# A change to a kernel

A Trainium2 kernel in Tile. Each change is traced through the code before it is run; then its result is given, and at the end why.

## The reference

~~~python
import math
import jax, jax.numpy as jnp
from jax import lax
import numpy as np
D_MODEL = 1024
BATCH = 1
SEQ = 512
DEPTH = 1
N_HEADS = 8
HEAD_DIM = 64
V_DIM = 2 * HEAD_DIM
QK_WIDTH = N_HEADS * 2 * HEAD_DIM
ATTN_WIDTH = N_HEADS * V_DIM
LRU_WIDTH = D_MODEL
LRU_BLOCKS = 8
LRU_BLOCK = LRU_WIDTH // LRU_BLOCKS
CONV_WIDTH = 4
LRU_C = 8.0
D_FF = 4 * D_MODEL
N_BUCKETS = 32
MAX_DISTANCE = 128
Q_BLOCK = 128
EPS = 1e-6
IN_WIDTH = 3 * QK_WIDTH // 2 * 0 + QK_WIDTH + QK_WIDTH + ATTN_WIDTH + 2 * LRU_WIDTH + 2 * D_MODEL
kernel_name = 'hybrid_diffattn_rglru_gated_block'
def rmsnorm(x, g):
    x32 = x.astype(jnp.float32)
    y = x32 * lax.rsqrt(jnp.mean(jnp.square(x32), axis=-1, keepdims=True) + EPS)
    return (y * g.astype(jnp.float32)).astype(x.dtype)
def rel_bucket(n):
    max_exact = N_BUCKETS // 2
    n = jnp.maximum(n, 0)
    nf = jnp.maximum(n, 1).astype(jnp.float32)
    large = max_exact + (jnp.log(nf / max_exact) / math.log(MAX_DISTANCE / max_exact)
                         * (N_BUCKETS - max_exact)).astype(jnp.int32)
    large = jnp.minimum(large, N_BUCKETS - 1)
    return jnp.where(n < max_exact, n, large)
def diff_attention(q, k, v, q_g, k_g, rel_bias, lam, subln_g, lambda_init):
    B, S = q.shape[0], q.shape[1]
    q = rmsnorm(q, q_g)
    k = rmsnorm(k, k_g)
    nb = S // Q_BLOCK
    qb = jnp.transpose(q.reshape(B, nb, Q_BLOCK, N_HEADS, 2, HEAD_DIM), (1, 0, 2, 3, 4, 5))
    k_pos = jnp.arange(S, dtype=jnp.int32)
    scale = HEAD_DIM ** -0.5
    bias_tab = rel_bias.astype(jnp.float32)
    def one_block(args):
        q_blk, blk = args
        q_pos = blk * Q_BLOCK + jnp.arange(Q_BLOCK, dtype=jnp.int32)
        rel = q_pos[:, None] - k_pos[None, :]
        bias = jnp.transpose(bias_tab[rel_bucket(rel)], (2, 0, 1))
        logits = jnp.einsum('bqhcd,bkhcd->bhcqk', q_blk, k).astype(jnp.float32) * scale
        logits = logits + bias[None, :, None]
        logits = jnp.where(rel >= 0, logits, -jnp.inf)
        p = jax.nn.softmax(logits, axis=-1)
        attn = p[:, :, 0] - lam * p[:, :, 1]
        return jnp.einsum('bhqk,bkhe->bqhe', attn.astype(v.dtype), v)
    out = lax.map(one_block, (qb, jnp.arange(nb, dtype=jnp.int32)))
    out = jnp.transpose(out, (1, 0, 2, 3, 4)).reshape(B, S, N_HEADS, V_DIM)
    out = rmsnorm(out, subln_g) * (1.0 - lambda_init)
    return out.reshape(B, S, ATTN_WIDTH)
def rg_lru_branch(xr, gr, conv_w, conv_b, w_a, b_a, w_x, b_x, lru_lambda):
    B, S, W = xr.shape
    gate = jax.nn.gelu(gr)
    xpad = jnp.pad(xr, ((0, 0), (CONV_WIDTH - 1, 0), (0, 0)))
    xc = conv_b
    for tap in range(CONV_WIDTH):
        xc = xc + xpad[:, tap:tap + S] * conv_w[tap]
    xblk = xc.reshape(B, S, LRU_BLOCKS, LRU_BLOCK)
    r = jax.nn.sigmoid(jnp.einsum('bsne,nef->bsnf', xblk, w_a) + b_a).reshape(B, S, W)
    i = jax.nn.sigmoid(jnp.einsum('bsne,nef->bsnf', xblk, w_x) + b_x).reshape(B, S, W)
    log_a = -LRU_C * r.astype(jnp.float32) * jax.nn.softplus(-lru_lambda.astype(jnp.float32))
    a = jnp.exp(log_a)
    mult = jnp.sqrt(-jnp.expm1(2.0 * log_a))
    b = mult * (i * xc).astype(jnp.float32)
    def combine(c1, c2):
        a1, b1 = c1
        a2, b2 = c2
        return a1 * a2, a2 * b1 + b2
    _, h = lax.associative_scan(combine, (a, b), axis=1)
    return (h.astype(xr.dtype)) * gate
def setup_inputs(seed: int = 0) -> dict:
    key = jax.random.key(seed)
    ks = jax.random.split(key, 24)
    f32 = jnp.float32
    nrm = lambda k, shape, scale: jax.random.normal(k, shape, f32) * scale
    gain = lambda k, shape: 1.0 + 0.05 * jax.random.normal(k, shape, f32)
    x = jax.random.normal(ks[0], (BATCH, SEQ, D_MODEL), f32)
    u = jax.random.uniform(ks[15], (DEPTH, LRU_WIDTH), f32, minval=0.9, maxval=0.999)
    a0 = u ** (1.0 / LRU_C)
    lru_lambda = jnp.log(a0) - jnp.log1p(-a0)
    return {
        'x': x,
        'norm_mix_g': gain(ks[1], (DEPTH, D_MODEL)),
        'w_in': nrm(ks[2], (DEPTH, D_MODEL, IN_WIDTH), D_MODEL ** -0.5),
        'q_norm_g': gain(ks[3], (DEPTH, HEAD_DIM)),
        'k_norm_g': gain(ks[4], (DEPTH, HEAD_DIM)),
        'lambda_q1': nrm(ks[5], (DEPTH, HEAD_DIM), 0.1),
        'lambda_k1': nrm(ks[6], (DEPTH, HEAD_DIM), 0.1),
        'lambda_q2': nrm(ks[7], (DEPTH, HEAD_DIM), 0.1),
        'lambda_k2': nrm(ks[8], (DEPTH, HEAD_DIM), 0.1),
        'subln_g': gain(ks[9], (DEPTH, V_DIM)),
        'conv_w': nrm(ks[10], (DEPTH, CONV_WIDTH, LRU_WIDTH), CONV_WIDTH ** -0.5),
        'conv_b': nrm(ks[11], (DEPTH, LRU_WIDTH), 0.02),
        'w_rg_a': nrm(ks[12], (DEPTH, LRU_BLOCKS, LRU_BLOCK, LRU_BLOCK), LRU_BLOCK ** -0.5),
        'b_rg_a': nrm(ks[13], (DEPTH, LRU_BLOCKS, LRU_BLOCK), 0.02),
        'w_rg_x': nrm(ks[14], (DEPTH, LRU_BLOCKS, LRU_BLOCK, LRU_BLOCK), LRU_BLOCK ** -0.5),
        'b_rg_x': nrm(ks[16], (DEPTH, LRU_BLOCKS, LRU_BLOCK), 0.02),
        'lru_lambda': lru_lambda,
        'w_proj_attn': nrm(ks[17], (DEPTH, ATTN_WIDTH, D_MODEL), ATTN_WIDTH ** -0.5),
        'w_proj_rnn': nrm(ks[18], (DEPTH, LRU_WIDTH, D_MODEL), LRU_WIDTH ** -0.5),
        'w_out': nrm(ks[19], (DEPTH, D_MODEL, D_MODEL), D_MODEL ** -0.5),
        'norm_mlp_g': gain(ks[20], (DEPTH, D_MODEL)),
        'w_up': nrm(ks[21], (DEPTH, D_MODEL, D_FF), D_MODEL ** -0.5),
        'w_down': nrm(ks[22], (DEPTH, D_FF, D_MODEL), D_FF ** -0.5),
        'rel_bias': nrm(ks[23], (N_BUCKETS, N_HEADS), 0.5),
    }
def reference(x, norm_mix_g, w_in, q_norm_g, k_norm_g, lambda_q1, lambda_k1, lambda_q2, lambda_k2,
              subln_g, conv_w, conv_b, w_rg_a, b_rg_a, w_rg_x, b_rg_x, lru_lambda,
              w_proj_attn, w_proj_rnn, w_out, norm_mlp_g, w_up, w_down, rel_bias):
    B, S, _ = x.shape
    offs = np.cumsum([QK_WIDTH, QK_WIDTH, ATTN_WIDTH, LRU_WIDTH, LRU_WIDTH, D_MODEL]).tolist()
    for l in range(DEPTH):
        lambda_init = 0.8 - 0.6 * math.exp(-0.3 * l)
        h = rmsnorm(x, norm_mix_g[l])
        proj = jnp.einsum('bsd,de->bse', h, w_in[l])
        q, k, v, xr, gr, g_attn, g_rnn = jnp.split(proj, offs, axis=-1)
        q = q.reshape(B, S, N_HEADS, 2, HEAD_DIM)
        k = k.reshape(B, S, N_HEADS, 2, HEAD_DIM)
        v = v.reshape(B, S, N_HEADS, V_DIM)
        lam = (jnp.exp(jnp.sum(lambda_q1[l].astype(jnp.float32) * lambda_k1[l].astype(jnp.float32)))
               - jnp.exp(jnp.sum(lambda_q2[l].astype(jnp.float32) * lambda_k2[l].astype(jnp.float32)))
               + lambda_init)
        attn_out = diff_attention(q, k, v, q_norm_g[l], k_norm_g[l], rel_bias, lam, subln_g[l], lambda_init)
        rnn_out = rg_lru_branch(xr, gr, conv_w[l], conv_b[l], w_rg_a[l], b_rg_a[l],
                                w_rg_x[l], b_rg_x[l], lru_lambda[l])
        y_attn = jnp.einsum('bse,ed->bsd', attn_out, w_proj_attn[l])
        y_rnn = jnp.einsum('bse,ed->bsd', rnn_out, w_proj_rnn[l])
        merged = jax.nn.sigmoid(g_attn) * y_attn + jax.nn.sigmoid(g_rnn) * y_rnn
        x = x + jnp.einsum('bsd,de->bse', merged, w_out[l])
        h2 = rmsnorm(x, norm_mlp_g[l])
        up = jnp.square(jax.nn.relu(jnp.einsum('bsd,df->bsf', h2, w_up[l])))
        x = x + jnp.einsum('bsf,fd->bsd', up, w_down[l])
    return x
_drawn_inputs = setup_inputs
def setup_inputs(seed=0):
    import zlib
    import numpy as np
    out = dict(_drawn_inputs(seed))
    spreads = {}
    factors = {'k_norm_g': 2.701, 'lambda_q1': 64.0, 'lambda_k2': 3.396, 'b_rg_a': 64.0, 'b_rg_x': 39.255}
    for name, (base, spread) in spreads.items():
        noise = np.random.default_rng([zlib.crc32(name.encode()), seed]).standard_normal(out[name].shape)
        drawn = base * np.exp(spread * noise) if base else spread * noise
        out[name] = __import__('jax').numpy.asarray(drawn.astype(out[name].dtype))
    for name, factor in factors.items():
        out[name] = (out[name] * factor).astype(out[name].dtype)
    return out
~~~

## The kernel

This version passes the check below. Parts that the changes do not touch are left out, as marked.

~~~python
# ... lines 1 to 4 stand in the diff
import concourse.tile as tile
from concourse import mybir
from concourse.masks import make_identity
from concourse._compat import with_exitstack
F32 = mybir.dt.float32
F32R = mybir.dt.float32r
I32 = mybir.dt.int32
AF = mybir.ActivationFunctionType
ALU = mybir.AluOpType
AX = mybir.AxisListType
ORDER = mybir.DependencyInfo(mybir.DependencyClass.NoSync, mybir.DependencyReason.DATA)
P = 128
S = 512
DM = 1024
NT = S // P
KT = DM // P
NH = 8
DFF = 4096
EPS = 1e-6
# ... lines 24 to 30 left out
def tile_block(ctx: ExitStack, tc: tile.TileContext, x, w_in, w_rga, w_rgx, w_pa, w_pr, w_o,
# ... lines 32 to 35 left out
    wp = ctx.enter_context(tc.tile_pool(name="wp", bufs=3))
    hp = ctx.enter_context(tc.tile_pool(name="hp", bufs=1))
    sm = ctx.enter_context(tc.tile_pool(name="sm", bufs=4))
# ... lines 39 to 44 left out
    nb = {"acc": 3, "at": 5}
    last = {}
    class InOrder:
        def __init__(self, engine):
            self.engine = engine
        def __getattr__(self, op):
            f = getattr(self.engine, op)
            def go(*a, **k):
                ins = f(*a, **k)
                i = ins.ins if hasattr(ins, "ins") else ins
                if self.engine in last:
                    tc.add_manual_dep(i, last[self.engine], ORDER, reason="order")
                last[self.engine] = i.name
                return ins
            return go
    V, A, G, T = InOrder(nc.vector), InOrder(nc.scalar), InOrder(nc.gpsimd), nc.tensor
    def psum(tag):
        return pp.tile([P, 512], F32, tag=tag, name=tag, bufs=nb[tag])
# ... lines 63 to 66 left out
    class Weights:
        def __init__(self, ahead, raws):
            self.reqs, self.raw, self.units, self.shift = [], [], [], []
# ... lines 70 to 75 left out
        def fetch(self):
            while len(self.raw) < min(len(self.reqs), len(self.units) + self.raws):
                src, a = self.reqs[len(self.raw)]
                raw = wp.tile([P, a, 1024 // a], F32, tag="wraw", name="wraw", bufs=2)
                nc.sync.dma_start(raw, src.rearrange("p (k c) -> p k c", k=a))
                self.raw.append(raw)
        def cast(self, late=None):
            assert slots[0] > 0
# ... lines 84 to 86 left out
            raw, a = self.raw[n], self.reqs[n][1]
            hi, lo = weight_pair(self.shift[n])
            A.copy(hi, raw)
            self.units.append((hi, lo))
            def rest():
                V.tensor_tensor(out=lo, in0=raw, in1=hi.bitcast(F32), op=ALU.subtract)
                self.raw[n] = None
                self.fetch()
            if late is None:
                rest()
# ... lines 97 to 101 left out
        def get(self):
            if len(self.units) == self.pos:
                self.cast()
            self.pos += 1
            return self.units[self.pos - 1]
        def free(self):
# ... lines 108 to 112 left out
    def split(hi, lo, src, scale=None):
# ... lines 114 to 119 left out
    def cols_proj(ws, acts, done, by_col=False, nu=2):
        kn = 4 * nu
        going.append(1)
        if by_col:
            us, ps = [ws.get() for _ in range(nu)], []
# ... lines 125 to 140 left out
        ps = [psum("acc"), psum("acc")]
# ... lines 142 to 160 left out
    def fill_in(filler, amount):
        owed[0] += amount
        while owed[0] > 0:
            got = next(filler, None)
# ... lines 165 to 179 left out
        V.tensor_scalar(out=t, in0=ss, scalar1=1.0 / n, scalar2=EPS, op0=ALU.mult, op1=ALU.add)
# ... lines 181 to 184 left out
            self.b = hp.tile([P, 2 * S + 48], F32R, tag="tail", name="tail")[:, :2 * S].rearrange("p (k s) -> p k s", s=S)
# ... lines 186 to 208 left out
    OQ, OK_, OV, OX, OG, OGA, OGR = (j * DM for j in range(7))
# ... lines 210 to 233 left out
    summed = [{p: dp.tile([P, 1024], F32, name=f"up{n}{p}") for p in ("M5", "M7", "M6", "M4")} for n in range(2, 8, 2)]
    def weight_sums(behind):
        t = stg.tile([P, 1024], F32, name="sum")
# ... lines 237 to 249 left out
    def gate_out(dst, j, ps, rb=None):
        u = unit("gate", F32)
        for c in range(2):
            src = ps[c]
            if rb is not None:
                src = u[:, c, :]
# ... lines 256 to 258 left out
    with tc.tile_pool(name="p1", bufs=1) as p1:
# ... lines 260 to 265 left out
        ssq = p1.tile([P, S], F32, name="ssq")
# ... lines 267 to 286 left out
        ps = [[psum("at"), psum("at")] for z in range(2)]
# ... lines 288 to 301 left out
        def two(k, zs=(0, 1)):
            for z in zs:
                for c in range(2):
                    w = ws[z][k // 4]
                    cs = slice(c * P, (c + 1) * P)
                    mm3(ps[z][c], (w[0][:, k % 4, cs], w[1][:, k % 4, cs]), (hu[0][:, k, :], hu[1][:, k, :]), k == 0, k == KT - 1)
# ... lines 308 to 315 left out
        late = []
# ... lines 317 to 340 left out
    V.tensor_scalar(out=qg, in0=smt[:, C_QG:C_QG + 1], scalar1=0.125, scalar2=None, op0=ALU.mult)
    kg = smt[:, C_KG:C_KG + 1]
    sg = cp.tile([P, 1], F32, name="sg")
    V.tensor_scalar(out=sg, in0=smt[:, C_SG:C_SG + 1], scalar1=1.0 - LAMBDA_INIT, scalar2=None, op0=ALU.mult)
    hb = cp.tile([P, 16], F32, name="hb")
    V.tensor_scalar(out=hb, in0=smt[:, C_BA:C_BA + 16], scalar1=0.5, scalar2=None, op0=ALU.mult)
# ... lines 347 to 352 left out
    wk = es_at.enter_context(tc.tile_pool(name="wk", bufs=1, reuse_waits="tile"))
    t2 = {n: wk.tile([P, 2], F32, name=n) for n in ("ls", "le")}
# ... lines 355 to 358 left out
    def toep_in(h):
        toep[h] = wk.tile([P, S], F32, tag="toep", name="toep", bufs=2)
        t0 = trep[h][0:1, :]
# ... lines 362 to 374 left out
    def bias_table():
# ... lines 376 to 386 left out
        for (c0, n), o in zip(parts, ohs):
            ps = psum("at")
# ... lines 389 to 402 left out
        V.tensor_tensor(out=pv, in0=lv[:, :, 0, :], in1=lv[:, :, 1, :], op=ALU.mult)
        ls, le = t2["ls"], t2["le"]
        V.tensor_reduce(out=ls, in_=pv, axis=AX.X, op=ALU.add)
        A.activation(le, ls, AF.Exp)
        V.scalar_tensor_tensor(out=lneg, in0=le[:, 1:2], scalar=-LAMBDA_INIT, in1=le[:, 0:1], op0=ALU.add, op1=ALU.subtract)
    def softplus():
        lam = smt[:, C_LM:C_LM + KT]
        ab, e, den, s, s2, po, tmp, mx = t8
        V.tensor_scalar(out=mx, in0=lam, scalar1=-1.0, scalar2=0.0, op0=ALU.mult, op1=ALU.max)
        V.memset(po, 1.0 / 17.0)
        A.activation(ab, lam, AF.Abs)
        A.activation(e, ab, AF.Exp, scale=-1.0)
        yield
        V.tensor_scalar(out=den, in0=e, scalar1=2.0, scalar2=None, op0=ALU.add)
# ... lines 417 to 419 left out
        V.tensor_tensor(out=s, in0=e, in1=tmp, op=ALU.mult)
        yield
        V.tensor_tensor(out=s2, in0=s, in1=s, op=ALU.mult)
# ... lines 423 to 428 left out
        V.tensor_tensor(out=tmp, in0=po, in1=s, op=ALU.mult)
        yield
        V.scalar_tensor_tensor(out=den, in0=tmp, scalar=2.0, in1=mx, op0=ALU.mult, op1=ALU.add)
        yield
        V.tensor_scalar(out=sp[:, 0, :], in0=den, scalar1=-4.0, scalar2=None, op0=ALU.mult)
        V.tensor_scalar(out=sp[:, 1, :], in0=den, scalar1=2.0, scalar2=None, op0=ALU.mult)
        yield
    def qkv_pair(j, qk, v):
# ... lines 437 to 455 left out
        def turn(qi, qn, gsc, hh):
            ps = psum("at")
# ... lines 458 to 479 left out
        banks = {o: [] for o in (OQ, OK_, OV)}
        qn = {o: [] for o in (OQ, OK_)}
        pend, half = [], []
        for o, qi, gsc in ((OK_, 1, kg), (OQ, 0, qg), (OV, None, None)):
            for t, cost in enumerate(proj(o, banks[o])):
                half.append(None)
                ready = half.pop(0) if len(half) > 2 else None
# ... lines 487 to 506 left out
    def attention(fills, qks, vs, pads):
# ... lines 508 to 537 left out
        def soft_b(s):
# ... lines 539 to 543 left out
            r2 = sm.tile([P, 1], F32, tag="r2", name="r2")
# ... lines 545 to 547 left out
        def turn(s):
# ... lines 549 to 580 left out
        def post_b(h):
            of, sq = st["of", h]
            ps = psum("at")
# ... lines 584 to 604 left out
        def at(step, f, *a):
# ... lines 606 to 642 left out
    def rnn_chunk(j, rp):
# ... lines 644 to 653 left out
        def conv(px):
# ... lines 655 to 667 left out
            def tail():
# ... lines 669 to 688 left out
        def gates(cs):
            for c in cs:
                t = 2 * j + c
                th = []
                for z in range(2):
                    ps = psum("at")
# ... lines 695 to 746 left out
    def y_rnn(mh):
        act = lambda k: (R[k][:, 0, :], R[k][:, 1, :])
        firsts = []
        for j in range(4):
# ... lines 751 to 762 left out
            if j == 1:
                ps = [[psum("acc"), psum("acc")] for _ in firsts]
# ... lines 765 to 792 left out
    with tc.tile_pool(name="rp", bufs=1, reuse_waits="tile") as rp:
# ... lines 794 to 796 left out
        def tick(cost):
# ... lines 798 to 802 left out
            while side and spare[0] > 0:
                spare[0] -= 1
                side.pop(0)()
# ... lines 806 to 808 left out
        for j in range(4):
            conv, gelu, gates, lru = rnn_chunk(j, rp)
            for n, cost in enumerate(cols_proj(wb, h_act, keep.append)):
                if pend and n == 2:
                    pend[0]((0,))
                if pend and n == 4:
                    pend[0]((1,))
                    side.extend(pend[1]())
                    pend = None
                tick(cost)
            side[:0] = conv(keep.pop())
            for cost in cols_proj(wb, h_act, keep.append):
                tick(cost)
            side.extend(gelu(keep.pop()))
# ... lines 823 to 827 left out
        side.extend(pend[1]())
        wa.ahead = 2
        while side:
# ... lines 831 to 837 left out
    nb = {"acc": 8}
    fin = ctx.enter_context(tc.tile_pool(name="fin", bufs=1, reuse_waits="tile"))
# ... lines 840 to 842 left out
    x2 = fin.tile([P, KT, S], F32, name="x2")
    for k in range(0, KT, 2):
        nc.sync.dma_start(x2[:, k:k + 2, :], x[:, k * S:(k + 2) * S].rearrange("p (k s) -> p k s", s=S))
    r2 = fin.tile([P, S], F32, name="r2")
    scratch = fin.tile([P, 4, S], F32, tag="us1", name="scratch")
    V.tensor_copy(onesr, ones)
    ssq = scratch[:, 1, :]
    owing, late = [], []
    def hi_part(dst, src):
        A.copy(dst[:, 0], src)
    def lo_part(dst, src):
        V.tensor_tensor(out=dst[:, 1], in0=src, in1=dst[:, 0].bitcast(F32), op=ALU.subtract)
    def sums_to(fs, a21, a11, a22, a12):
        for m, (x, y, op) in enumerate(((a21, a22, ALU.subtract), (fs[:, 0], a11, ALU.subtract), (a11, a21, ALU.subtract), (a12, fs[:, 1], ALU.add))):
            V.tensor_tensor(out=fs[:, m], in0=x, in1=y, op=op)
    def merged(j):
        def done(ps):
            q = [fin.tile([P, 2, 256], F32, tag=f"q{j % 2 * 2 + c}", name="q") for c in range(2)]
            d = h2[:, :, j]
            for c in range(2):
                t = 2 * j + c
                V.tensor_tensor(out=x2[:, t, :], in0=ps[c], in1=x2[:, t, :], op=ALU.add)
                A.activation(q[c], x2[:, t, :].rearrange("p (u s) -> p u s", u=2), AF.Copy, scale=smt[:, C_G2 + t:C_G2 + t + 1])
# ... lines 866 to 868 left out
            def sums():
                fs = fin.tile([P, 4, 256], F32, tag="fs", name="fs")
                sums_to(fs, *(q[m // 2][:, m % 2] for m in (1, 0, 3, 2)))
                if j == 3:
                    late.append(lambda: hi_part(d[:, :, 4:8], fs))
                else:
                    hi_part(d[:, :, 4:8], fs)
                late.append(lambda: lo_part(d[:, :, 4:8], fs))
            def squares():
                for c in range(2):
                    t = 2 * j + c
                    sq = ssq if t == 0 else scratch[:, 2 + t % 2, :]
                    A.activation(sq, x2[:, t, :], AF.Square)
                    if t:
                        late.append(lambda sq=sq: V.tensor_tensor(out=ssq, in0=ssq, in1=sq, op=ALU.add))
            owing.extend((squares, sums) if j == 3 else (sums, squares))
        return cols_proj(wb, lambda k: mT[k], done)
    FORM = {"M1": 0, "M4": 1, "M2": 2, "M5": 3, "M6": 4, "M7": 5, "M3": 6}
    ACT8 = {"M1": 0, "M4": 3, "M2": 2, "M5": 4, "M6": 5, "M7": 6, "M3": 7}
    BANK = {"M2": "X", "M5": "Z", "M3": "Z"}
    ORDER7 = ("M1", "M5", "M6", "M2", "M7", "M3", "M4")
    every = (0, 1, 2, 3)
    steps = []
    def products(kind, a, order=ORDER7):
        steps.extend((kind, a, p, every) for p in order)
    for d in range(4):
        if d:
            products("up", 2 * d)
# ... lines 897 to 904 stand in the diff
    number = {o: n for n, o in enumerate(ops)}
    class Task:
        def __init__(self, engine, us, go, after, land):
# ... lines 908 to 915 stand in the diff
        return t
    def join(t, *after):
        for x in after:
# ... lines 919 to 925 stand in the diff
    places = ["wp"] * 4 + ["fin"]
    def load_task(what, src):
        def go(tag):
            t = (wp if tag == "wraw" else fin).tile([P, 4, 256], F32, tag=tag, name="raw", bufs=len(buffers[tag]))
            nc.sync.dma_start(t, src.rearrange("p (k c) -> p k c", k=4))
            raw[what] = t
        t = task("SP", 0.1, go, (), LOAD)
        t.raw = what
        users[what] = [t]
        return t
    def cast_task(o, what, after):
        n = number[o]
        def go():
            place = places[n % len(places)]
# ... lines 940 to 953 stand in the diff
    def weight_tasks(kind, a):
        def unit(p, what, *after):
            o = kind, a, p
            casts[o] = cast_task(o, what, after)
            lows[o] = low_task(o, what, (casts[o],))
# ... lines 959 to 965 stand in the diff
            users[y].append(t)
            return t
        if kind == "pl":
            for p in ("b0", "b2", "b1", "b3"):
                unit(p, (kind, a, p), load_task((kind, a, p), w_up[a, int(p[1])]))
        elif kind == "up":
            for p in ORDER7:
                b = {"M1": 0, "M2": 2, "M3": 3}.get(p)
                unit(p, (kind, a, p), load_task((kind, a, p), summed[a // 2 - 1][p] if b is None else w_up[a, b]))
        else:
            b = w_dn[2 * a[0] + a[1]].rearrange("a b p c -> (a b) p c") if kind == "dn" else w_up[a]
            w = [(kind, a, f"b{q}") for q in range(4)]
            l = [load_task(w[q], b[q]) for q in range(4)]
            m1 = unit("M1", w[0], l[0])
            s5 = grow("DVE", w[0], w[1], m1, l[1])
            m5 = unit("M5", w[0], s5)
            s7 = grow("POOL", w[1], w[3], s5, l[3])
            s6 = grow("DVE", w[0], w[3], m5, l[3])
            m6 = unit("M6", w[0], s6)
            s4 = grow("POOL", w[0], w[2], m6, l[2])
            unit("M2", w[2], l[2])
# ... lines 987 to 989 left out
    for kind, a in dict.fromkeys(s[:2] for s in steps):
        weight_tasks(kind, a)
    two = lambda b: b.rearrange("p (u s) -> p u s", u=2)
    one = lambda t: t.rearrange("p (m u) s -> p m u s", m=1)
    made = {}
    def begin(n):
        if forms[n] is None:
            if n % 2:
                t = fin.tile([P, 7168 + 64], F32R, tag="us1", name="us")[:, 48:48 + 7168]
            else:
                t = hp.tile([P, 7168], F32R, tag="hT", name="us")
# ... lines 1001 to 1003 left out
    def quarter(n, i):
        if (n, i) not in quads:
            quads[n, i] = fin.tile([P, 2, 256], F32, tag=q_tag(n, i), name="q")
        return quads[n, i]
    def rest(n, m):
        if (n, "r", m) not in quads:
            quads[n, "r", m] = (fin if m else hp).tile([P, 2, 2, 256], F32, tag="fs" if m else "tail", name="fs")
        return quads[n, "r", m]
    def hi_go(n, f0, f1, src):
        def go():
            begin(n)
            hi_part(forms[n][:, :, f0:f1], src())
        return go
    def lo_go(n, f0, f1, src):
        return lambda: lo_part(forms[n][:, :, f0:f1], src())
    def squared(q, src):
        A.activation(q, src, AF.Relu)
        A.activation(q, q, AF.Square)
    held = {}
    def first_use(tag, t):
        join(t, *held.get(tag, ()))
# ... lines 1025 to 1032 stand in the diff
            made[n, f] = h, l
        if n >= 2:
            join(h, last_of_chunk[n // 2 - 1])
        if n == 1:
            join(h, norm_split)
        return h, l
    def total_task(n, m, *after):
        def go():
            q = [quarter(n, i) for i in range(4)]
            fs = [rest(n, k) for k in range(m // 2 + 1)]
# ... lines 1043 to 1049 stand in the diff
        held.setdefault(tag, []).append(t)
        if m == 3:
            held["tail"].append(t)
        for i in ((0, 2), (1,), (1, 0), (3,))[m]:
            held[q_tag(n, i)].append(t)
        return t
    def totals(n, q0, q1, q2, q3):
# ... lines 1057 to 1075 stand in the diff
            return [t]
        i, f = {"M2": (1, 0), "M7": (2, 1), "M3": (3, 2)}[p]
        def go():
            q = quarter(n, i)
            if p == "M7":
# ... lines 1081 to 1088 stand in the diff
        return [t]
    def plain_posts(n, c, u, pe, state):
        out = []
# ... lines 1092 to 1098 stand in the diff
            if u == 1:
                join(t, state[i])
            state[i] = t
            out.append(t)
            if u == 1 and i:
                form_tasks(n, (0, 0, 1, 2)[i], (0, 1, 2, 3)[i], lambda i=i: one(quarter(n, i)), (t,), q_tag(n, i))
        if c == u == 1:
            totals(n, *(state[i] for i in range(4)))
        return out
    DOWN = {"M1": (0, 0, 1), "M2": (0, 0, 1), "M6": (1, 0, -1), "M5": (1, 1, 1), "M7": (1, 1, -1), "M3": (1, 0, 1), "M4": (0, 1, 1)}
    scale_tasks = {}
    def down_posts(a, p, pe, us):
        ch, m = a
        c, h, sign = DOWN[p]
        t0, s = 4 * m + 2 * c, slice(256 * h, 256 * h + 256)
        def place():
            return x2[:, t0 + us.start:t0 + us.stop, s]
        def go():
            ps = banks["dn", a, BANK.get(p, "Y")]
            b = ps[us.start][:, :256].rearrange("p (o s) -> p o s", o=1) if isinstance(ps, tuple) else two(ps)[:, us]
            o = place()
            if sign < 0:
                V.tensor_tensor(out=o, in0=o, in1=b, op=ALU.subtract)
# ... lines 1122 to 1128 stand in the diff
            def scaled():
# ... lines 1130 to 1136 stand in the diff
        return [t]
    done_at = {}
    s2 = hp.tile([P, 2, S], F32R, tag="tail", name="s2")
    I = InOrder(nc.tensor)
    ready = [lambda: casts[ops[0]].go()]
    for n in range(3):
        ready.append(lambda n=n: (lows[ops[n]].go(), casts[ops[n + 1]].go()))
    first = [t for t in plan if t.raw][:4]
    n_ready = [0]
    def load():
        while first and (len(first) > 2 or len(wb.raw) == len(wb.reqs)):
            t = first.pop(0)
            t.start = -20.0
            tag = ("ra", "rb", "wraw", "wraw")[3 - len(first)]
            buffers[tag].append(t.raw)
            del buffers[tag][0]
            t.go(tag)
    def ahead():
        load()
        if slots[0] > 0 and ops[n_ready[0]] in raw:
            slots[0] -= 1
            ready[n_ready[0]]()
            n_ready[0] += 1
    for j in range(4):
        if j == 2:
            wb.raws = 2
        for n, _ in enumerate(merged(j)):
            load()
            while late and n == 1:
                late.pop(0)()
            if j == 3 and n == 0:
                ahead()
                ahead()
            while owing and n == 0:
                owing.pop(0)()
    ahead()
    ahead()
    for n in range(n_ready[0]):
        casts[ops[n]].start = -20.0
        if n < n_ready[0] - 1:
            lows[ops[n]].start = -20.0
# ... lines 1178 to 1189 stand in the diff
    state = {}
    def bank_task(key, us, go, after, fresh):
        if fresh:
            seq.append(key)
            if len(seq) > 8:
                after = list(after) + queue[seq[-9]]
        else:
            after = list(after) + queue.get(key, [])
        return task("PE", us, go, after)
    def norm_go():
        ps = banks["norm"] = psum("acc")
        for z in range(2):
            I.matmul(ps, onesr.broadcast_to([P, P]), s2[:, z], start=z == 0, stop=z == 1)
    def product_go(o, pairs, u, fresh):
        kind, a, p = o
# ... lines 1205 to 1212 stand in the diff
            for v in range(u.start, u.stop):
                d = banks[b][v][:, :256] if split_y else banks[b][:, 256 * v:256 * v + 256]
                for z, i in enumerate(pairs):
                    for e, (l, r) in enumerate(((hi, 0), (hi, 1), (lo, 0))):
                        act = h2[:, r, i, ACT8[p]] if kind != "dn" else forms[2 * a[0] + i // 2][:, r, f, i % 2]
                        I.matmul(d, l[:, i, P * v:P * v + P], act, start=fresh and z == e == 0 and (v == 0 or split_y),
                                 stop=i == 3 and e == 2, skip_group_check=True)
        return go
    def plain_go(o, half):
        kind, a, p = o
        oc, kc = int(p[1]) % 2, int(p[1]) // 2
        def go():
            hi, lo = units[o]
            if kc == half == 0:
                for u in range(2):
                    banks[kind, a, oc, u] = psum("acc")
            for m in range(4 * half, 4 * half + 4):
                u, i = (m // 4, m % 4) if kc else (m % 2, m // 2)
                for e, (l, r) in enumerate(((hi, 0), (hi, 1), (lo, 0))):
                    I.matmul(banks[kind, a, oc, u], l[:, i, P * u:P * u + P], h2[:, r, i, 2 * kc:2 * kc + 2], start=kc == i == e == 0, stop=kc == 1 and i == 3 and e == 2)
        return go
    for kind, a, p, pairs in steps:
        o = kind, a, p
        if kind == "pl":
# ... lines 1237 to 1253 stand in the diff
            continue
        if (kind, a) not in state:
            state[kind, a] = {}
        b = kind, a, BANK.get(p, "Y")
        split_y = kind == "dn" and a[0] == 3 and b[2] == "Y"
        fresh = b not in queue
        after = [lows[o]]
        if kind == "dn":
            after += [x for i in pairs for x in made[2 * a[0] + i // 2, FORM[p]]]
        elif a == 1 and p in ("M5", "M6", "M7", "M3"):
            after.append(low3)
        end = 3 in pairs
        posts = []
# ... lines 1267 to 1273 stand in the diff
            else:
                queue[key] = []
        queue[b] = posts
        if end:
            free_at[o] = pe
        if kind == "dn" and a[1] == 1:
            last_of_chunk[a[0]] = pe
# ... lines 1281 to 1341 stand in the diff
    n = np.maximum(d, 0)
    nf = np.maximum(n, 1).astype(np.float32)
    large = 16 + (np.log(nf / np.float32(16)) / np.float32(math.log(8.0)) * np.float32(16)).astype(np.int32)
    b = np.where(n < 16, n, np.minimum(large, NBUCKET - 1))
    oh = np.zeros((64, TW), np.float32)
    for y in range(TW):
        oh[b[y] if d[y] >= 0 else NBUCKET, y] = 1.0
    return oh
def kernel(**inputs):
    import concourse.bacc as _bacc
    from concourse.bass_utils import run_bass_kernel_spmd as _run
    g = {k: np.asarray(v) for k, v in inputs.items()}
    pt = lambda a: a.reshape(-1, KT, P).transpose(2, 0, 1).reshape(P, -1)
    smalls = np.concatenate([
        pt(g["conv_w"][0]), pt(g["conv_b"]), pt(g["b_rg_a"].reshape(1, DM)), pt(g["b_rg_x"].reshape(1, DM)), pt(g["lru_lambda"]),
# ... lines 1357 to 1366 left out
    for name, a in ins.items():
# ... lines 1368 to 1370 left out
    args.append(nc.dram_tensor("out_0_dram", (DM, S), F32, kind="ExternalOutput").ap())
# ... lines 1372 to 1374 left out
    return r.results[0]["out_0_dram"].T.reshape(1, S, DM)
~~~

## The check

Each version is built for the chip and then run in the instruction-level simulator with its race detector on. The run must end, and the outputs must be finite and agree with the reference within bounds. A version can fail by a data race, a semaphore race, a deadlock, NaN or inf, wrong values, a read of memory that it has not written, or a refusal by the build. The simulator fills memory that was never written with NaN and refuses most reads of bytes that still belong to an earlier tile. Tile gives a tile its slot at its first write; tiles of one tag take their slots in the order in which the code first writes them, while other ready work may be reordered; a deadlock over slots is found when the kernel is built.

## Change 1, to the kernel above

~~~diff
--- before.py
+++ after.py
@@ -1,4 +1,6 @@
+import heapq
 import math
+import random
 from contextlib import ExitStack
 import numpy as np
 import concourse.bass as bass
@@ -897,8 +899,8 @@
         else:
             products("pl", 0, ("b0", "b2", "b1", "b3"))
         products("uq", 2 * d + 1)
-        products("dn", (d, 0), ("M1", "M2"))
-        steps.extend(("dn", (d, 0), p, q) for p, q in (("M5", (0, 1)), ("M6", every), ("M5", (2, 3))))
+        products("dn", (d, 0), ("M1",))
+        steps.extend(("dn", (d, 0), p, q) for q, ps in (((0, 1), ("M2", "M5", "M6")), ((2, 3), ("M6", "M2", "M5"))) for p in ps)
         products("dn", (d, 0), ("M7", "M3", "M4"))
         products("dn", (d, 1))
     ops = list(dict.fromkeys(s[:3] for s in steps))
@@ -908,8 +910,8 @@
             self.engine, self.us, self.go, self.after, self.land = engine, us, go, list(after), us + land
             self.then, self.start, self.due, self.raw, self.frees = [], None, None, None, []
     plan = []
-    def task(engine, us, go, after=(), land=0.0):
-        t = Task(engine, us, go, [x for x in after if x is not None], land)
+    def task(engine, us, go, after=(), land=None):
+        t = Task(engine, us, go, [x for x in after if x is not None], AFTER.get(engine, 0.0) if land is None else land)
         for x in t.after:
             x.then.append(t)
         plan.append(t)
@@ -919,7 +921,10 @@
             if x is not None and x not in t.after:
                 t.after.append(x)
                 x.then.append(t)
-    LOAD, SUM = 4.4, 4.9
+    LOAD, SUM, HOP, TRIES = 4.4, 4.9, 0.06, 400
+    AFTER = {"PE": 0.17, "DVE": 0.09, "ACT": 0.09}
+    dve = lambda columns: 0.08 + 0.00105 * columns
+    act = lambda columns: 0.1 + 0.00085 * columns
     raw, units, quads, forms, banks = {}, {}, {}, [None] * 8, {}
     users = {}
     buffers = {"ra": [None], "rb": [None], "wraw": [None, None]}
@@ -940,14 +945,14 @@
             own = place == "fin"
             units[o] = weight_pair((0 if own else 64) if o[0] != "pl" else 192 if own else 0, fin if own else None)
             A.copy(units[o][0], raw[what])
-        t = task("ACT", 1.05, go, after)
+        t = task("ACT", act(1024), go, after)
         users[what].append(t)
         return t
     def low_task(o, what, after):
         def go():
             hi, lo = units[o]
             V.tensor_tensor(out=lo, in0=raw[what], in1=hi.bitcast(F32), op=ALU.subtract)
-        t = task("DVE", 1.16, go, after)
+        t = task("DVE", dve(1024), go, after)
         users[what].append(t)
         return t
     casts, lows = {}, {}
@@ -959,7 +964,7 @@
             return lows[o]
         def grow(engine, x, y, *after):
             if engine == "DVE":
-                t = task("DVE", 1.16, lambda: V.tensor_tensor(out=raw[x], in0=raw[x], in1=raw[y], op=ALU.add), after)
+                t = task("DVE", dve(1024), lambda: V.tensor_tensor(out=raw[x], in0=raw[x], in1=raw[y], op=ALU.add), after)
             else:
                 t = task("POOL", 0.9, lambda: G.dma_start(raw[x], raw[y], accum_op=ALU.add), after, SUM)
             users[x].append(t)
@@ -1025,8 +1030,8 @@
         held[tag] = []
     def form_tasks(n, f0, f1, src, after, *tags):
         w = f1 - f0
-        h = task("ACT", 0.22 + 0.42 * w, hi_go(n, f0, f1, src), after)
-        l = task("DVE", 0.1 + 0.53 * w, lo_go(n, f0, f1, src), (h,))
+        h = task("ACT", act(512 * w), hi_go(n, f0, f1, src), after)
+        l = task("DVE", dve(512 * w), lo_go(n, f0, f1, src), (h,))
         for tag in tags:
             held.setdefault(tag, []).extend((h, l))
         for f in range(f0, f1):
@@ -1043,7 +1048,7 @@
             x, y, op = ((0, 2, ALU.subtract), (None, 1, ALU.subtract), (1, 0, ALU.subtract), (3, None, ALU.add))[m]
             f = fs[0][:, 0 if m == 1 else 1]
             V.tensor_tensor(out=fs[m // 2][:, m % 2], in0=f if x is None else q[x], in1=f if y is None else q[y], op=op)
-        t = task("DVE", 0.63, go, after)
+        t = task("DVE", dve(512), go, after)
         tag = "fs" if m >= 2 else "tail"
         if m % 2 == 0:
             first_use(tag, t)
@@ -1057,19 +1062,23 @@
         t0 = total_task(n, 0, q0, q2)
         t1 = total_task(n, 1, t0, q1)
         t2 = total_task(n, 2, q0, q1)
-        t3 = total_task(n, 3, t1, q3)
-        form_tasks(n, 3, 5, lambda: rest(n, 0), (t0, t1), "tail")
+        t3 = total_task(n, 3, t1, q3, t2)
+        if n % 2:
+            for f in (4, 3):
+                form_tasks(n, f, f + 1, lambda f=f: rest(n, 0)[:, f - 3:f - 2], (t1 if f == 4 else t0,), "tail")
+        else:
+            form_tasks(n, 3, 5, lambda: rest(n, 0), (t0, t1), "tail")
         form_tasks(n, 5, 7, lambda: rest(n, 1), (t2, t3), "fs")
     def up_posts(n, a, p, pe, state):
         bank = lambda: banks["uq" if n % 2 else "up", a, BANK.get(p, "Y")]
         if p in ("M1", "M5", "M6"):
             i = {"M1": 1, "M5": 2, "M6": 3}[p]
-            t = task("ACT", 0.62, lambda: A.copy(quarter(n, i), two(bank())), (pe,))
+            t = task("ACT", act(512), lambda: A.copy(quarter(n, i), two(bank())), (pe,))
             first_use(q_tag(n, i), t)
             state[i] = t
             return [t]
         if p == "M4":
-            t = task("ACT", 1.26, lambda: squared(quarter(n, 0), two(bank())), (pe,))
+            t = task("ACT", 0.1 + 2 * act(512), lambda: squared(quarter(n, 0), two(bank())), (pe,))
             first_use(q_tag(n, 0), t)
             held[q_tag(n, 0)].append(t)
             totals(n, t, state[1], state[2], state[3])
@@ -1081,8 +1090,8 @@
                 V.tensor_tensor(out=q, in0=q, in1=two(bank()), op=ALU.subtract)
             else:
                 V.tensor_tensor(out=q, in0=two(bank()), in1=q, op=ALU.add if p == "M2" else ALU.subtract)
-        t = task("DVE", 0.66, go, (pe, state[i]))
-        s = task("ACT", 1.26, lambda: squared(quarter(n, i), quarter(n, i)), (t,))
+        t = task("DVE", dve(512), go, (pe, state[i]))
+        s = task("ACT", 0.1 + 2 * act(512), lambda: squared(quarter(n, i), quarter(n, i)), (t,))
         held[q_tag(n, i)].append(s)
         state[i] = s
         form_tasks(n, f, f + 1, lambda: one(quarter(n, i)), (s,), q_tag(n, i))
@@ -1092,7 +1101,7 @@
         for i, b in zip(((1, 0), (3, 2))[c], range(2)):
             def go(i=i, b=b):
                 squared(quarter(n, i)[:, u], banks["pl", n, c, u][:, 256 * b:256 * b + 256])
-            t = task("ACT", 0.85, go, (pe,))
+            t = task("ACT", 0.1 + 2 * act(256), go, (pe,))
             if u == 0:
                 first_use(q_tag(n, i), t)
             held[q_tag(n, i)].append(t)
@@ -1122,7 +1131,7 @@
             else:
                 V.tensor_tensor(out=o, in0=b, in1=o, op=ALU.add)
         w = us.stop - us.start
-        t = task("DVE", 0.66 if w == 2 else 0.41, go, [pe] + [scale_tasks[x] for x in range(t0 + us.start, t0 + us.stop)] * (ch == 0))
+        t = task("DVE", dve(256 * w), go, [pe] + [scale_tasks[x] for x in range(t0 + us.start, t0 + us.stop)] * (ch == 0))
         for x in range(us.start, us.stop):
             done_at.setdefault((t0 + x, h), []).append(t)
         if ch == 3 and p in ("M2", "M7", "M3", "M4"):
@@ -1130,7 +1139,7 @@
                 o = place()
                 V.tensor_tensor(out=o, in0=o, in1=r2[:, s].rearrange("p (o s) -> p o s", o=1).broadcast_to([P, w, 256]), op=ALU.mult)
                 nc.sync.dma_start(out[(t0 + us.start) * P:(t0 + us.stop) * P, s].rearrange("(u p) s -> p u s", p=P), o)
-            k = task("DVE", 0.66 if w == 2 else 0.41, scaled, (turned,))
+            k = task("DVE", dve(256 * w), scaled, (turned,))
             for x in range(us.start, us.stop):
                 join(k, *done_at[t0 + x, h])
             k.land += 3.0
@@ -1178,12 +1187,12 @@
     owing.pop(0)()
     while late:
         late.pop(0)()
-    sum3 = task("DVE", 1.7, owing.pop(0))
-    high3 = task("ACT", 1.05, lambda: late.pop(0)(), (sum3,))
-    low3 = task("DVE", 1.16, lambda: late.pop(0)(), (high3,))
+    sum3 = task("DVE", 4 * dve(256), owing.pop(0))
+    high3 = task("ACT", act(1024), lambda: late.pop(0)(), (sum3,))
+    low3 = task("DVE", dve(1024), lambda: late.pop(0)(), (high3,))
     held["q2"], held["q3"], held["fs"] = [sum3], [sum3], [sum3, high3, low3]
-    norm_high = task("ACT", 0.62, lambda: A.copy(s2[:, 0], ssq))
-    norm_split = task("DVE", 0.63, lambda: V.tensor_tensor(out=s2[:, 1], in0=ssq, in1=s2[:, 0].bitcast(F32), op=ALU.subtract), (norm_high,))
+    norm_high = task("ACT", act(512), lambda: A.copy(s2[:, 0], ssq))
+    norm_split = task("DVE", dve(512), lambda: V.tensor_tensor(out=s2[:, 1], in0=ssq, in1=s2[:, 0].bitcast(F32), op=ALU.subtract), (norm_high,))
     turned = None
     last_of_chunk, pe, queue, seq = {}, None, {}, []
     free_at = {}
@@ -1205,8 +1214,8 @@
         b, f = (kind, a, BANK.get(p, "Y")), FORM[p]
         split_y = kind == "dn" and a[0] == 3 and b[2] == "Y"
         def go():
-            if b not in banks:
-                banks[b] = (psum("acc"), psum("acc")) if split_y else psum("acc")
+            if fresh:
+                banks[b] = (*banks.get(b, ()), psum("acc")) if split_y else psum("acc")
             hi, lo = units[o]
             if kind == "dn" and a[1] == 0 and p == "M1" and u.start == 0:
                 I.matmul((banks[b][0] if split_y else banks[b])[:, :64], hi[:, 0, :P], forms[2 * a[0]][:, 0, f, 0, :64], start=True, stop=True)
@@ -1237,17 +1246,19 @@
             oc, kc = int(p[1]) % 2, int(p[1]) // 2
             for half in range(2):
                 pe = task("PE", 2.73, plain_go(o, half), (pe, lows[o]))
+                pe.label = o
                 if kc == half == 0:
                     seq.extend((kind, a, oc, u) for u in range(2))
                 if kc:
                     queue[kind, a, oc, half] = plain_posts(a, oc, half, pe, state)
             if p == "b3":
                 pe = task("PE", 0.46, norm_go, (pe, norm_split))
+                pe.label = "norm"
                 seq.append("norm")
-                turn = task("DVE", 0.66, lambda: V.tensor_scalar(out=r2, in0=banks["norm"], scalar1=1.0 / DM, scalar2=EPS, op0=ALU.mult, op1=ALU.add), (pe,))
+                turn = task("DVE", dve(512), lambda: V.tensor_scalar(out=r2, in0=banks["norm"], scalar1=1.0 / DM, scalar2=EPS, op0=ALU.mult, op1=ALU.add), (pe,))
                 queue["norm"] = [turn]
                 for t in range(KT):
-                    scale_tasks[t] = task("DVE", 0.63, lambda t=t: V.tensor_tensor(out=x2[:, t, :], in0=x2[:, t, :], in1=r2, op=ALU.mult), (turn,))
+                    scale_tasks[t] = task("DVE", dve(512), lambda t=t: V.tensor_tensor(out=x2[:, t, :], in0=x2[:, t, :], in1=r2, op=ALU.mult), (turn,))
                 turned = task("DVE", 3.35, lambda: V.reciprocal(r2, r2), scale_tasks.values())
                 held["tail"] = [pe]
             free_at[o] = pe
@@ -1267,7 +1278,8 @@
         for u in (slice(0, 1), slice(1, 2)) if split_y else (slice(0, 2),):
             key = (*b, u.start) if split_y else b
             pe = bank_task(key, 2.73 * len(pairs) / 4 * (u.stop - u.start) / 2, product_go(o, pairs, u, fresh), [pe, *after], fresh)
-            if split_y or end:
+            pe.label = (o, pairs, u.start)
+            if end:
                 now = down_posts(a, p, pe, u) if kind == "dn" else up_posts(a, a, p, pe, state[kind, a])
                 queue[key] = now
                 posts += now
@@ -1281,61 +1293,104 @@
     for n, o in enumerate(ops):
         if n >= len(places):
             join(casts[o], free_at[ops[n - len(places)]])
-    HOP = 0.15
-    left = {t: len(t.then) for t in plan}
+        if n:
+            join(casts[o], casts[ops[n - 1]])
     clk = 0.0
     for t in plan:
         if t.engine == "PE":
-            t.due = clk
+            t.ideal = clk
             clk += t.us
-    todo = [t for t in plan if not t.then]
-    while todo:
-        t = todo.pop()
-        late_start = min([x.due - t.land - (HOP if x.engine != t.engine else 0.0) for x in t.then], default=2e3)
-        t.due = late_start if t.due is None else min(t.due, late_start)
-        for x in t.after:
-            left[x] -= 1
-            if not left[x]:
-                todo.append(x)
-    assert all(t.due is not None for t in plan)
-    free = {"PE": 0.0, "DVE": 3.0, "ACT": 3.0, "POOL": 0.0, "SP": 0.0}
     began = [t for t in plan if t.start is not None]
-    wait = [t for t in plan if t.start is None]
-    end_of = lambda t: t.start + t.land
-    busy_raw = lambda what: what is not None and any(x.start is None or end_of(x) > now for x in users[what])
-    now = 0.0
-    while wait:
-        for e in free:
-            if free[e] > now + 1e-9:
-                continue
-            best = None
-            for t in wait:
-                if t.engine != e or best is not None and best.due <= t.due:
+    begun = {t: t.start for t in began}
+    first_held = {g: list(h) for g, h in buffers.items()}
+    def hop(x, t):
+        return HOP if x.engine != t.engine else x.us - x.land if x.engine == "PE" else 0.0
+    def set_due():
+        left = {t: len(t.then) for t in plan}
+        for t in plan:
+            t.due = t.ideal if t.engine == "PE" else 2e3
+        todo = [t for t in plan if not t.then]
+        while todo:
+            t = todo.pop()
+            for x in t.after:
+                x.due = min(x.due, t.due - x.land - hop(x, t))
+                left[x] -= 1
+                if not left[x]:
+                    todo.append(x)
+    def lay_out(rank):
+        for t in plan:
+            t.start = begun.get(t)
+        held_by = {g: list(h) for g, h in first_held.items()}
+        free = {"PE": 0.0, "DVE": 3.0, "ACT": 3.0, "POOL": 0.0, "SP": 0.0}
+        left = {t: sum(x.start is None for x in t.after) for t in plan}
+        coming, ready = [], {e: [] for e in free}
+        tags = {}
+        open_users = {w: sum(x.start is None for x in u) for w, u in users.items()}
+        raw_free = {}
+        def comes(t):
+            heapq.heappush(coming, (max([x.start + x.land + hop(x, t) for x in t.after], default=0.0), t.id))
+        for t in plan:
+            if t.start is None and not left[t]:
+                comes(t)
+        now = 0.0
+        todo = len(plan) - len(began)
+        while todo:
+            while coming and coming[0][0] <= now + 1e-9:
+                t = plan[heapq.heappop(coming)[1]]
+                heapq.heappush(ready[t.engine], (rank[t.id], t.id))
+            for e in free:
+                if free[e] > now + 1e-9 or not ready[e]:
                     continue
-                if any(x.start is None or end_of(x) + (HOP if x.engine != e else 0.0) > now + 1e-9 for x in t.after):
-                    continue
-                if t.raw and all(busy_raw(h[0]) for h in buffers.values()):
-                    continue
-                best = t
-            if best is not None:
-                best.start = now
-                free[e] = now + best.us
-                wait.remove(best)
-                if best.raw:
-                    tag = min((g for g, h in buffers.items() if not busy_raw(h[0])), key=lambda g: max((end_of(x) for x in users.get(buffers[g][0], ())), default=-30.0))
-                    buffers[tag].append(best.raw)
-                    del buffers[tag][0]
-                    best.go = lambda go=best.go, tag=tag: go(tag)
-        times = [v for v in free.values() if v > now + 1e-9]
-        times += [x for t in plan if t.start is not None for x in (end_of(t), end_of(t) + HOP) if x > now + 1e-9]
-        if wait:
-            now = min(times)
+                t = plan[ready[e][0][1]]
+                if t.raw:
+                    can = [g for g, h in held_by.items() if h[0] is None or not open_users[h[0]] and raw_free.get(h[0], -1.0) <= now + 1e-9]
+                    if not can:
+                        continue
+                    tags[t] = min(can, key=lambda g: raw_free.get(held_by[g][0], -1.0))
+                    held_by[tags[t]] = held_by[tags[t]][1:] + [t.raw]
+                heapq.heappop(ready[e])
+                t.start = now
+                free[e] = now + t.us
+                todo -= 1
+                for w in t.uses:
+                    open_users[w] -= 1
+                    raw_free[w] = max(raw_free.get(w, -1.0), t.start + t.land)
+                for x in t.then:
+                    left[x] -= 1
+                    if not left[x]:
+                        comes(x)
+            times = [v for e, v in free.items() if v > now + 1e-9]
+            times += [coming[0][0]] if coming else []
+            times += [v for v in raw_free.values() if v > now + 1e-9] if ready["SP"] else []
+            now = min([v for v in times if v > now + 1e-9], default=1e4)
+            if now > 1e3:
+                return now, None
+        return max(t.start + t.us for t in plan if t.engine == "PE"), tags
+    for n, t in enumerate(plan):
+        t.id = n
+        t.uses = [w for w, u in users.items() if t in u]
+    set_due()
+    rank = [t.due for t in plan]
+    best, tags = lay_out(rank)
+    rng = random.Random(1)
+    import time; t0=time.time(); print("first", best)
+    for n in range(TRIES):
+        at = rng.uniform(-20.0, best)
+        other = [r + (rng.gauss(0.0, 2.0) if t.engine != "PE" and at < t.due < at + 30.0 else 0.0) for r, t in zip(rank, plan)]
+        got = lay_out(other)[0]
+        if got <= best:
+            best, rank = got, other
+    print("time", time.time()-t0)
+    best, tags = lay_out(rank)
+    print("model PE end", best, "ideal", clk, {e: sum(t.us for t in plan if t.engine == e) for e in ("DVE", "ACT", "POOL")})
     pes = [t for t in plan if t.engine == "PE"]
-    print("model PE end", pes[-1].start + pes[-1].us, "ideal", sum(t.us for t in pes), {e: sum(t.us for t in plan if t.engine == e) for e in free})
     for x, t in zip(pes, pes[1:]):
-        if t.start - x.start - x.us > 0.2: print("stall at", round(t.start, 1), round(t.start - x.start - x.us, 2), pes.index(t), [(y.engine, round(end_of(y), 2)) for y in t.after if end_of(y) > t.start - 0.3])
-    for t in sorted((t for t in plan if t not in began), key=lambda t: t.start):
-        t.go()
+        if t.start - x.start - x.us > 0.2: print("stall at", t.label, round(t.start, 1), round(t.start - x.start - x.us, 2), pes.index(t), [(y.engine, round(y.start + y.land, 2)) for y in t.after if y.start + y.land > t.start - 0.3])
+    for t in sorted((t for t in plan if t not in begun), key=lambda t: t.start):
+        if t in tags:
+            t.go(tags[t])
+        else:
+            t.go()
     es_ps.close()
 def _onehot():
     d = 511 - np.arange(TW)
~~~

### Trace

1. Hunks in order.
 - Imports: `heapq`, `random`.
 - Down steps of `("dn", (d, 0))`: M1 whole, then halves M2, M5, M6 on pairs (0,1) and M6, M2, M5 on (2,3). Touches accumulation banks X, Y, Z.
 - `task`: `land=None` takes a default from `AFTER`; new `HOP`, `dve`, `act`. Only modelled times.
 - Cast, low, grow, form, total and post tasks: durations.
 - `totals`: t3 also follows t2; odd n converts forms 4 and 3 separately. Touches tags "tail", "fs" and "us1".
 - `product_go`: banks allocated `if fresh`, the split Y pair one at a time.
 - Labels on PE tasks; posts only `if end`.
 - Casts chained; the list scheduler rewritten with a seeded search; debugging prints.

2. Do the halves accumulate correctly? `BANK` puts M2 in X, M5 and M3 in Z, the rest in Y. For (0,0): M1 has `fresh` true and opens Y. M2 on (0,1) finds X not in `queue`, so `start=fresh and z == e == 0 and (v == 0 or split_y)` fires once, at v=0. The Trainium skill's PSUM page says that a first matmul clears the has-written bits over the whole bank, and that later unflagged matmuls overwrite where a bit is clear. So v=1, in the other 256 columns, overwrites and then adds. M2 on (2,3) has `fresh` false because `queue[b] = posts` stored an empty list, so it adds. M5 in Z does likewise. Three groups are open at once, but in three different banks, so no clear reaches another group.

3. Can M6 write Y before the M1 result is read? M6 on (0,1) is not fresh, so `after = list(after) + queue.get(key, [])` brings in the M1 posts; only then does `queue[key] = []` empty the entry. M6 on (2,3) follows through the `pe` chain. Its post subtracts Y after pair 3, before M7, which waits on that post. M5's post reads Z before M3 adds to it. Each sum read holds the same products as before the change.

4. Does chunk 3 break, where Y is two banks? With u=0:1, `(*banks.get(b, ()), psum("acc"))` gives a tuple of one; with u=1:2, a tuple of two. `fresh` is computed before the u loop, so both allocate. The M1 helper matmul uses `banks[b][0]`, which exists. The post for u=0 indexes `ps[us.start]`, that is `ps[0]`, valid even if it runs before the second allocation. For M6 halves the old condition `split_y or end` would have subtracted a half sum; `if end` avoids that. Keys `(*b, 0)` and `(*b, 1)` are stored even on a half step.

5. Bank slots: "acc" has 8. A fresh key appends to `seq`, and the ninth waits on `queue[seq[-9]]`. A group opens three keys, or four when split, so eight back lies at least one complete group earlier, with final posts. Allocations now occur one per `seq` entry: Y0 at u=0, Y1 at u=1. PE tasks form a single chain, so code order equals `seq` order.

6. Weight slots: `ops` still lists M1, M2, M5, M6, M7, M3, M4, since first appearance decides. Completion is now M6, M2, M5. Cast n joins `free_at[ops[n - len(places)]]`, five back; `free_at` is set only at `end`, so a half-used unit is held. M2, M5 and M6 live together need three of five units. The new join to `casts[ops[n - 1]]` fixes the first-write order of the high parts. Is it cyclic? In dn, M5's cast needs `s5`, after M1's low part; M2's cast needs only `l[2]`. M1, M2, M5, M6 is consistent. In uq the order M1, M5, M6, M2 also agrees. The lines for M7, M3 and M4 of these groups are left out.

7. New form slices, n odd: `rest(n, 0)` is [P,2,2,256]. For f=4, `[:, 1:2]` is [P,1,2,256], which t1 wrote (m=1, index 1); for f=3, `[:, 0:1]`, written by t0. Destination `forms[n][:, :, 4:5]` with part 0 matches one form. `lambda f=f` binds the value. Both set `made` and hold "tail". `begin(n)` allocates at whichever runs first, and every high part joins the preceding chunk. Engine and operand kinds are unchanged.

8. `rest(n, 1)`: t2 does `first_use("fs")`, whereas t3 has no such guard. Formerly t3 could be placed first; t2 now precedes it explicitly. This tightens the order.

9. Does the rewritten layout keep a topological order? `left` counts unstarted predecessors, duplicates included, and each duplicate decrements once through `then`. `comes` takes the maximum of start, land and hop. For PE to PE, hop is `x.us - x.land`, giving start + us; elsewhere land is positive. So a successor starts strictly later and the sort cannot swap them. Started tasks depend on started tasks in the printed code, so none restarts. Loads need `not open_users[h[0]]` and `raw_free` passed, so a raw buffer's readers are emitted before its next load. "wraw" rotates through `held_by[...][1:] + [t.raw]`, in slot order.

10. Could a search order expose an edge missing from `after`? For n=0, `plain_posts` calls `totals` at b3, and afterwards `held["tail"] = [pe]` drops n=0's readers. The n=1 first use of "tail" therefore joins only the norm. If it were emitted before an n=0 reader, the single "tail" slot would block. The n=1 total needs uq's M1, M5 and M6 plus M4, seven products of about 5.5 later. The n=0 readers are ready well before and carry earlier due values; perturbation is 2.0 wide per step. The norm itself starts right after b3's second half if `norm_split` is done, before n=0's "tail" totals can be ready. Improbable, though no printed edge forbids it.

11. Can the layout fail outright? A jam returns 1e4 with `tags` None, and in the final layout `t.start - x.start` in the stall loop would raise an error. A perturbed jam is rejected by `got <= best`. The first layout uses due order; outside the "up" groups, four raw buffers hold one group of four loads, and w0 to w3 of a group are due before the next group's. No jam is visible. The search is 400 short host runs, seeded.

12. Names: `act` inside `product_go` and `y_rnn` is local; `ready`, `left` and `free` in `lay_out` are local; `t0=time.time()` is not read by the nested functions that have their own. Every PE task gets a `label` before printing. `end_of` and `busy_raw` have no remaining printed use. `t.ideal` is set for all PE tasks before `set_due`.

13. Weighing: arithmetic, bank groups and slot order all close. The remaining risk is a slot deadlock from the unjoined "tail" reader in step 10, or a jam in step 11; neither is shown. The riskiest new access is the half M6 accumulation into Y between other banks' halves, closed by `after = list(after) + queue.get(key, [])` with `if end`. The forecast is a pass.

Verdict before the run: it passes the check (chance of passing: 81 in 100).

### Result

The version passed the check.

## Why change 1 passed

A near version gave wrong values:

~~~text
output 0 (1, 512, 1024): relative error 1.876e-01 (under 2e-2 is asked for); farthest at (0, 120, 432): -2.10471773147583 for 2.2252416610717773
~~~

From that version to this one:

~~~diff
--- before.py
+++ after.py
@@ -1280,5 +1280,5 @@
             pe = bank_task(key, 2.73 * len(pairs) / 4 * (u.stop - u.start) / 2, product_go(o, pairs, u, fresh), [pe, *after], fresh)
             pe.label = (o, pairs, u.start)
-            if split_y or end:
+            if end:
                 now = down_posts(a, p, pe, u) if kind == "dn" else up_posts(a, a, p, pe, state[kind, a])
                 queue[key] = now
~~~

The change halves M6: each `("dn", (d, 0))` group now runs it on pairs (0, 1) and later on (2, 3), both adding into bank Y. A post may read that sum only after pair 3. `if end:`, with `end = 3 in pairs`, holds it back; the first half takes `queue[key] = []`.

The near version kept `if split_y or end:`. `split_y` is true only for Y in chunk 3, so in `("dn", (3, 0))` M6 posted after each half. Bank Y is not cleared between them (`fresh` is false), so the post after (2, 3) subtracted the full sum on top of the half sum, and M1, which Y already held, and M6's pairs (0, 1) counted twice. M2 and M5 use X and Z, so they were safe.

The message fits. `DOWN["M6"]` is (1, 0, -1), so with m = 0 the post touches tiles 2 and 3, features 256 to 511, sequence 0 to 255. The farthest element is sequence 120, feature 432, in tile 3. All accesses were ordered, so only values went wrong.

In the kernel before the change the same condition was harmless: only M5 was halved, in Z, and M6 ran on `every`. The deciding rule, that a sum is read once all pairs have been added, comes from the code.

On a chip. No chip run of this version is shown, and a pass in the simulator leaves that open.

The trace in hindsight. Step 4 decided it: the old condition "would have subtracted a half sum", and `if end` prevents that.

Step 7 is false in "every high part joins the preceding chunk": only `n >= 2` joins `last_of_chunk[n // 2 - 1]`; n = 1 joins `norm_split`, and n = 0 neither.

Step 10 is false in "seven products of about 5.5": a whole uq product is 2.73, so seven are about 19.1.

The pass settles steps 10 and 11 for the seeded schedule built. Step 6 left M7, M3 and M4 to left-out lines, and step 11's "No jam is visible" was a guess.

To carry over. When a product step is split into partial steps adding into one bank, check that every condition that emits a reader of that bank fires only on the last part, including special cases such as a split bank in the last chunk.
